# A change to a kernel

A Trainium2 kernel in Tile. Each change is traced through the code before it is run; then its result is given, and at the end why.

## The inputs

From the reference program:

~~~python
D_MODEL = 1024
BATCH = 1
SEQ = 256
DEPTH = 1
GRID_W = 64
CTX_LEN = 256
MLA_HEADS = 8
MLA_Q_RANK = 256
MLA_KV_RANK = 256
MLA_NOPE = 64
MLA_ROPE = 32
MLA_V = 64
MLA_SCALE = (MLA_NOPE + MLA_ROPE) ** -0.5
Q_BLOCK = 128
RET_HEADS = 4
RET_DK = 128
RET_DV = 128
RET_CHUNK = 128
D_FF = 2816
CONV_WIDTH = 3
ROPE_BASE = 10000.0
EPS = 1e-6
MLA_WIDTH = MLA_HEADS * MLA_V
RET_WIDTH = RET_HEADS * RET_DV
MIX_WIDTH = MLA_WIDTH + RET_WIDTH
IN_SIZES = (MLA_Q_RANK, MLA_KV_RANK, MLA_ROPE, RET_HEADS * RET_DK, RET_HEADS * RET_DK, RET_WIDTH, RET_WIDTH)
IN_SPLITS = tuple(int(v) for v in np.cumsum(IN_SIZES)[:-1])
IN_COLS = int(sum(IN_SIZES))
CHUNK = 64
D_MIX = D_MODEL
SWA_HEAD_DIM = 64
SWA_HEADS = (D_MIX // 2) // SWA_HEAD_DIM
SWA_KV_HEADS = 2
SWA_WIDTH = SWA_HEADS * SWA_HEAD_DIM
SWA_KV_WIDTH = SWA_KV_HEADS * SWA_HEAD_DIM
WINDOW = 128
WINDOW_CHUNKS = WINDOW // CHUNK
HGRN_HEAD_DIM = 128
HGRN_WIDTH = D_MIX - SWA_WIDTH
D_IN = sum(IN_SIZES_2)
MEM_LEN = 256
def setup_inputs(seed=0):
    out = dict(first_inputs(seed))
    for name, value in second_inputs(seed + 1).items():
        if name != "x":
            out[name + "_2"] = value
    return out
def setup_inputs(seed=0):
    import zlib
    import numpy as np
    out = dict(_drawn_inputs(seed))
    spreads = {}
    factors = {'g_norm1': 7.161,
     'g_q': 8.0,
     'g_kv': 8.0,
     'g_ret': 8.0,
     'g_norm2': 6.408,
     'conv_b': 6.005,
     'sinks_2': 64.0,
     'hgrn_lb_2': 5.966}
    for name, (base, spread) in spreads.items():
        noise = np.random.default_rng([zlib.crc32(name.encode()), seed]).standard_normal(out[name].shape)
        drawn = base * np.exp(spread * noise) if base else spread * noise
        out[name] = __import__('jax').numpy.asarray(drawn.astype(out[name].dtype))
    for name, factor in factors.items():
        out[name] = (out[name] * factor).astype(out[name].dtype)
    return out
~~~

## The kernel

This version passes the check below. Parts that the changes do not touch are left out, as marked.

~~~python
import math
from contextlib import ExitStack, nullcontext
import numpy as np
import concourse.bass as bass
import concourse.tile as tile
from concourse import mybir
F32 = mybir.dt.float32
F32R = mybir.dt.float32r
BF16 = mybir.dt.bfloat16
U32 = mybir.dt.uint32
AF = mybir.ActivationFunctionType
ALU = mybir.AluOpType
AX = mybir.AxisListType
PSUM = bass.MemoryType.PSUM
P = 128
T = 256
D = 1024
KD = D // P
FF = 2816
KF = FF // P
EPS = 1e-6
RET_DK = 128
LAG = 6
PR = {}
ORD = 0
NA = (1, 2)
NB = (1, 2)
WEAVE = 'DmmDmmDmmDmmEmmEmmEmmEmmFrrFrFrF'
MLA_ACT = (1, 3, 5, 7)
MLA_PRS = "VVVVVVVV"
MOD = "VAVAVAVA"
MID = 1
GPU = 4
GPN = 16
ADAX = ()
START = 'mmamaxmaaXmaacmaamCakmaamamaam'
# ... lines 37 to 42 stand in the diff
ADAP = ()
FM_COLS = {}
# ... lines 45 to 58 stand in the diff
CST = {}
_o = 0
for _n, _w in (("ident", 128), ("mcos", 64), ("msin", 64), ("rcos", 128), ("rsin", 256), ("wexp", 4),
               ("dl", 384), ("ipos", 256), ("jpos", 256)):
    CST[_n] = (_o, _o + _w)
    _o += _w
# ... lines 65 to 72 left out
def body(tc, A, out):
    nc = tc.nc
    es = ExitStack()
    with es:
        _body(nc, tc, A, out, es)
def _body(nc, tc, A, out, es):
    pool = lambda name, bufs=1, **kw: es.enter_context(tc.tile_pool(name=name, bufs=bufs, **kw))
# ... lines 80 to 82 left out
            def g(*a, **k):
                with hp(n):
                    return f(*a, **k)
# ... lines 86 to 88 left out
    ps = pool("ps", space=PSUM)
    sm = pool("sm", bufs=3)
    per = pool("per")
    def acc_tile():
        return ps.tile([P, 512], F32, tag="acc", name="acc", bufs=4)
    def tr_tile():
        return ps.tile([P, 512], F32, tag="tr", name="tr", bufs=2)
    def at_tile():
        return ps.tile([P, 512], F32, tag="at", name="at", bufs=2)
    def small(w=1, tag="sm", bufs=None):
        kw = {} if bufs is None else {"bufs": bufs}
        return sm.tile([P, w], F32, tag=f"{tag}{w}", name=f"{tag}{w}", **kw)
    fm = cp.tile([P, NFM], F32, name="fm")
    FM = lambda n, i=None: (fm[:, FM_COLS[n][0]:FM_COLS[n][1]] if i is None
                            else fm[:, FM_COLS[n][0] + i:FM_COLS[n][0] + i + 1])
    def bc_row(dst, name, a=0, b=None):
        o, e = ROW_COLS[name]
        e = e if b is None else o + b
        o = o + a
        nc.sync.dma_start(dst, A["rows"][0:1, o:e].broadcast_to([P, e - o]))
    mhalf = cp.tile([P, 8], F32, name="mhalf")
    nc.vector.memset(mhalf, -0.5)
    ones = cp.tile([P, P], F32, name="ones")
    nc.vector.memset(ones, 1.0)
    ident = cp.tile([P, P], F32, name="ident")
    nc.sync.dma_start(ident, A["cst1"][:, 0:128])
    junk = cp.tile([P, 512], BF16, name="junk")
    def finish_rstd(ss, w=1):
        r = small(w, "rs")
        nc.gpsimd.tensor_scalar(out=r, in0=ss, scalar1=EPS, scalar2=None, op0=ALU.add)
        nc.gpsimd.tensor_tensor(out=r, in0=r, in1=mhalf[:, 0:w], op=ALU.pow)
        return r
    def mean_sq(a, n, ss):
        nc.scalar.activation(junk[:, 0:a.shape[-1]], a, AF.Square, scale=n ** -0.5, accum_out=ss)
    def rstd2(ss):
        r = small(1, "rs")
        nc.gpsimd.tensor_scalar(out=r, in0=ss[:, 0:1], scalar1=ss[:, 1:2], scalar2=EPS, op0=ALU.add, op1=ALU.add)
        nc.gpsimd.tensor_tensor(out=r, in0=r, in1=mhalf[:, 0:1], op=ALU.pow)
        return r
    def rms(a, n):
        parts = [a[:, i:min(i + 512, n)] for i in range(0, n, 512)]
        ss = small(len(parts), "ss")
# ... lines 131 to 133 left out
    def split_from(h, l, src):
        nc.scalar.copy(h, src)
        nc.vector.tensor_tensor(out=l, in0=src, in1=h.bitcast(F32), op=ALU.subtract)
    def transpose_split(src, dh, dl, nblk):
        for b in range(0, nblk, 4):
            m = min(4, nblk - b)
            t = tr_tile()
            for j in range(m):
                nc.tensor.transpose(t[:, j * P:(j + 1) * P], src[:, (b + j) * P:(b + j + 1) * P], ident)
            tv = t[:, 0:m * P].rearrange("p (j n) -> p j n", j=m)
            split_from(dh[:, b:b + m, :], dl[:, b:b + m, :], tv)
    class Xt:
        def __init__(self, pl, tag, nk, n, bufs):
            self.h = pl.tile([P, nk, n], F32R, tag=tag + "h", name=tag + "h", bufs=bufs)
            self.l = pl.tile([P, nk, n], F32R, tag=tag + "l", name=tag + "l", bufs=bufs)
        def half(self, t):
            return self.h[:, :, t * P:(t + 1) * P], self.l[:, :, t * P:(t + 1) * P]
    def mm3(accs, xh, xl, wh, wl, first, last):
        n = len(accs)
        seq = [(i, f) for f in range(3) for i in range(n)]
        if last:
            seq = [(i, f) for i in range(n) for f in range(3)]
        for i, f in seq:
            nc.tensor.matmul(accs[i], lhsT=xl if f == 2 else xh, rhs=wl[i] if f == 1 else wh[i],
                             start=first and f == 0, stop=last and f == 2)
    class Weights:
# ... lines 160 to 165 left out
        def raw(self):
            return self.base.tile([P, 1024], F32, tag="raw", name="raw", bufs=self.nraw)
        def pair(self):
            n = self.n
            self.n += 1
            late = self.ext is not None and (n // self.next) % 2
            pl, tag, bufs = (self.ext, "x", self.next) if late else (self.base, "w", self.nsplit)
            return [pl.tile([P, 1024], F32R, tag=tag + c, name=tag + c, bufs=bufs) for c in "hl"]
        def unit(self, ap, nk, width, gains=None):
            n = nk * width
# ... lines 176 to 182 left out
            if gains is None:
                nc.scalar.copy(wh[:, 0:n], raw[:, 0:n])
                self.cnt += 1
                eng = nc.gpsimd if GPU and self.ext is None and self.cnt % GPU == 0 and self.cnt > GPN else nc.vector
                eng.tensor_tensor(out=wl[:, 0:n], in0=raw[:, 0:n], in1=wh[:, 0:n].bitcast(F32), op=ALU.subtract)
            else:
                for k in range(nk):
                    s = slice(k * width, (k + 1) * width)
                    nc.scalar.activation(wh[:, s], raw[:, s], AF.Copy, scale=gains[k])
                    nc.vector.scalar_tensor_tensor(out=wl[:, s], in0=raw[:, s], scalar=gains[k],
                                                   in1=wh[:, s].bitcast(F32), op0=ALU.mult,
                                                   op1=ALU.subtract)
            return wh, wl
    class Unit:
        def __init__(self, W, ap, ks, width, gain=None):
            self.W, self.ap, self.ks, self.width, self.gain = W, ap, ks, width, gain
            self.t = None
        def get(self):
            if self.t is None:
                g = None if self.gain is None else [FM(self.gain, k) for k in self.ks]
                self.t = self.W().unit(self.ap, len(self.ks), self.width, g)
            return self.t
    def gemm_fm(accs, X, u, nb):
        wh, wl = u.get()
        for j, k in enumerate(u.ks):
            for wt, xt, fl in ((wh, X.h, 0), (wh, X.l, 1), (wl, X.h, 2)):
                for b in range(nb):
                    o = j * u.width + b * P
                    nc.tensor.matmul(accs[b // 2][:, (b % 2) * T:(b % 2 + 1) * T], lhsT=wt[:, o:o + P],
                                     rhs=xt[:, k, :], start=k == 0 and fl == 0 and b % 2 == 0,
                                     stop=k == 7 and fl == 2, skip_group_check=True)
    def units_for(W, w, c0, width, K, gain=None):
        nk = max(1, min(K, 1024 // width))
        res = []
# ... lines 217 to 230 stand in the diff
    vm = [KV((P, D)) for _ in range(2)]
    A2 = per.tile([P, 8], F32, name="A2")
    B2 = per.tile([P, 8], F32, name="B2")
    XT = lambda: Xt(per, "xT", 8, T, 2)
    bct = lambda: per.tile([P, D], F32, tag="bc", name="bc", bufs=2)
    WP = Weights(pool("wp"), 5, 4)
    W = lambda: WP
    with ExitStack() as e1:
        p1 = lambda name, bufs=1: e1.enter_context(tc.tile_pool(name=name, bufs=bufs))
        s8 = p1("s8p")
        s = p1("s1")
        S8 = lambda shape=(P, 8, T), dt=F32: s8.tile(list(shape), dt, tag="s8", name="s8", bufs=4)
        S4 = lambda shape=(P, 1024), dt=F32: s.tile(list(shape), dt, tag="s4", name="s4", bufs=9)
        S2 = lambda shape=(P, 512), dt=F32: s.tile(list(shape), dt, tag="s2", name="s2", bufs=5)
        S1 = lambda shape=(P, 256), dt=F32: s.tile(list(shape), dt, tag="s1k", name="s1k", bufs=NS1)
# ... lines 246 to 250 left out
        for t in range(2):
            m = S4()
            nc.sync.dma_start(m, A["mem"][t * P:(t + 1) * P, :])
            memr.append(m)
        nc.sync.dma_start(fm, A["fm"])
# ... lines 256 to 261 left out
        def ada_unit(g, k, acc):
            raw = W().raw()
            nc.sync.dma_start(raw, A["w_ada"][k * P:(k + 1) * P, g * 1024:(g + 1) * 1024])
# ... lines 265 to 275 left out
        def ada_fm(acc, bias, dst, ns=1):
# ... lines 277 to 281 left out
            for i in range(ns):
                nc.vector.tensor_tensor(out=dst[:, 8 * i:8 * i + 8].rearrange("p (q b) -> p q b", b=2), in0=tv[:, i, :, :],
                                        in1=FM(bias).rearrange("p (q b) -> p q b", b=2), op=ALU.add)
        def ada_bc(acc, dst):
            rows = ada_rows(acc)
            for i in range(2):
# ... lines 288 to 291 left out
                d = dst[:, i * 512:(i + 1) * 512]
                nc.vector.tensor_tensor(out=d, in0=d, in1=t, op=ALU.add)
        def scale_gain(dst, sc, gname):
            nc.vector.scalar_tensor_tensor(out=dst, in0=sc, scalar=1.0, in1=FM(gname), op0=ALU.add, op1=ALU.mult)
# ... lines 296 to 299 left out
        def mem_norm():
            t = tr_tile()
            for i in range(2):
# ... lines 303 to 305 left out
                nc.tensor.matmul(t[:, i * P:(i + 1) * P], lhsT=ones, rhs=d, start=True, stop=True)
            nc.vector.tensor_copy(rmb, t[:, 0:T])
        for g in range(2):
            st = {}
            def k_step(u, i, g=g, st=st):
                if i == 0:
                    st["acc"] = [acc_tile(), acc_tile()]
                wh, wl = u.get()
                for j, k in enumerate(u.ks):
                    for wt, xt, fl in ((wh, memT_h, 0), (wh, memT_l, 1), (wl, memT_h, 2)):
                        for b in range(4):
                            nc.tensor.matmul(st["acc"][b // 2][:, (b % 2) * T:(b % 2 + 1) * T],
                                             lhsT=wt[:, j * 512 + b * P:j * 512 + (b + 1) * P],
                                             rhs=xt[:, k, :], start=k == 0 and fl == 0 and b % 2 == 0,
                                             stop=k == 7 and fl == 2, skip_group_check=True)
                if i == 3:
                    for b in range(2):
                        nc.vector.tensor_tensor(out=kTm[g][:, b * 2:b * 2 + 2, :],
                                                in0=st["acc"][b].rearrange("p (j n) -> p j n", j=2),
                                                in1=rmb.unsqueeze(1).broadcast_to([P, 2, T]), op=ALU.mult)
            for i, u in enumerate(units_for(W, A["wk_x"], g * 512, 512, 8, "g_mem")):
                mem_steps.append(lambda u=u, i=i, f=k_step: f(u, i))
        for g in range(2):
            st = {}
            def v_step(u, i, g=g, st=st):
                if i == 0:
                    st["acc"] = [acc_tile(), acc_tile()]
                for t in range(2):
                    sl = slice(t * P, (t + 1) * P)
                    gemm_unit([st["acc"][t]], (memT_h[:, :, sl], memT_l[:, :, sl]), u, 8)
                    if i == 3:
                        nc.scalar.activation(vm[t][:, g * 512:(g + 1) * 512], st["acc"][t], AF.Copy, scale=rmem[t])
            for i, u in enumerate(units_for(W, A["wv_x"], g * 512, 512, 8, "g_mem")):
# ... lines 339 to 342 left out
        def norm_T(src, dst, t):
            r = rms(src, D)
            n = S4()
            nc.scalar.activation(n, src, AF.Copy, scale=r)
            for b in range(0, 8, 4):
# ... lines 348 to 350 left out
                nc.scalar.copy(dst[:, b:b + 4, t * P:(t + 1) * P], tt.rearrange("p (j n) -> p j n", j=4))
        n_mem = n_ada = 0
        ctxr = []
        for ch in START:
# ... lines 355 to 362 left out
            elif ch == "x":
                for t in range(2):
                    nc.sync.dma_start(xr[t], A["x"][t * P:(t + 1) * P, :])
            elif ch == "c":
                for t in range(2):
                    m = S4()
                    nc.sync.dma_start(m, A["ctx"][t * P:(t + 1) * P, :])
                    ctxr.append(m)
            elif ch == "k":
                nc.sync.dma_start(c1, A["cst1"][:, 128:NC1])
            elif ch == "X":
                for t in range(2):
                    norm_T(xr[t], xnT, t)
# ... lines 376 to 381 left out
        sh1 = small(16, "sh1", 1)
        sc1 = small(16, "sc1", 1)
        ada_fm(ada0[1], "b_sc1", sc1, 2)
        ada_fm(ada0[0], "b_sh1", sh1, 2)
# ... lines 386 to 388 left out
        def mod_split(xnT, sh, sc):
            X = XT()
            for k in range(8):
                if MOD[k] == "A":
                    nc.scalar.activation(xnT[:, k, :], xnT[:, k, :], AF.Identity, scale=sc[:, k:k + 1],
                                         bias=sh[:, k:k + 1])
                else:
                    (nc.vector if MOD[k] == "V" else nc.gpsimd).tensor_scalar(
                        out=xnT[:, k, :], in0=xnT[:, k, :], scalar1=sc[:, k:k + 1], scalar2=sh[:, k:k + 1],
                        op0=ALU.mult, op1=ALU.add)
                if k % 4 == 3:
                    q = slice(k - 3, k + 1)
# ... lines 401 to 406 left out
        bc_row(rdec, "ret_decay")
        lg = cp.tile([P, 8], F32, name="lg")
        nc.scalar.activation(lg, rdec, AF.Exp)
# ... lines 410 to 417 left out
        nc.scalar.activation(wst, wst, AF.Exp)
# ... lines 419 to 426 left out
        bc_row(gt1, "b_gt1")
        bc_row(gt2, "b_gt2")
        def ada_done(g, acc):
            if g in ADAP:
                if g in (2, 5):
                    ada_bc(acc, gt1 if g == 2 else gt2)
                else:
                    ada_fm(acc, "b_sh2" if g == 3 else "b_sc2", B2 if g == 3 else A2)
            elif g in (2, 5):
                dst = gt1 if g == 2 else gt2
                for i in range(2):
                    t = tr_tile()
                    nc.tensor.matmul(t, lhsT=ones, rhs=acc[:, i * 512:(i + 1) * 512], start=True, stop=True)
                    d = dst[:, i * 512:(i + 1) * 512]
                    nc.vector.tensor_tensor(out=d, in0=d, in1=t, op=ALU.add)
# ... lines 442 to 446 left out
                nc.vector.tensor_tensor(out=B2 if g == 3 else A2, in0=t[:, 0:8], in1=FM("b_sh2" if g == 3 else "b_sc2"),
                                        op=ALU.add)
# ... lines 449 to 476 left out
        def proj(c0, width, toks, res, ticks=0):
# ... lines 478 to 585 left out
        for u in us:
            wh, wl = u.get()
            k = u.ks[0]
            for t in range(2):
                sl = slice(t * P, (t + 1) * P)
                mm3([a[:, 0:384] for a in aqq[t]], cqT_h[:, k, sl], cqT_l[:, k, sl],
                    [wh[:, 0:384], wh[:, 384:768]], [wl[:, 0:384], wl[:, 384:768]], k == 0, k == 1)
        for t in range(2):
            qtm = S4((P, 8, 96))
            for i in range(2):
                nc.scalar.activation(qtm[:, 4 * i:4 * i + 4, :], aqq[t][i][:, 0:384].rearrange("p (h e) -> p h e", h=4),
                                     AF.Copy, scale=rq_rs[t])
# ... lines 598 to 605 left out
        us = [Unit(W, A["w_ukv"][k * P:(k + 1) * P, :], [k], 1024, "g_kv") for k in range(2)]
# ... lines 607 to 618 left out
        for i in range(4):
            a = acc_tile()
            for k in range(2):
                wh, wl = wkv[k]
                sl = slice(i * P, (i + 1) * P)
                mm3([a], ckT_h[:, k, sl], ckT_l[:, k, sl], [wh[:, 512:1024]], [wl[:, 512:1024]], k == 0, k == 1)
# ... lines 625 to 627 left out
        def mla_half(t):
            ts_ = slice(t * P, (t + 1) * P)
            o = tr_tile()
            sums = small(8, "sums")
            rc = small(8, "rc")
            for hp_ in range(4):
                pTs = []
                for h in (2 * hp_, 2 * hp_ + 1):
                    sc = at_tile()
                    nc.tensor.matmul(sc, lhsT=qTa[0:96, h, ts_], rhs=kTa[h // 4][0:96, h % 4, :],
                                     start=True, stop=True)
                    mx = small(1, "mx")
                    nc.vector.tensor_reduce(out=mx, in_=sc, axis=AX.X, op=ALU.max)
                    nc.vector.tensor_scalar(out=mx, in0=mx, scalar1=-SC, scalar2=None, op0=ALU.mult)
                    pr = S2()
                    nc.scalar.activation(pr, sc, AF.Exp, scale=SC, bias=mx, accum_out=sums[:, h:h + 1])
                    nc.vector.reciprocal(rc[:, h:h + 1], sums[:, h:h + 1])
                    if MLA_PRS[h] == "A":
                        nc.scalar.activation(pr, pr, AF.Copy, scale=rc[:, h:h + 1])
                    else:
                        (nc.gpsimd if MLA_PRS[h] == "P" else nc.vector).tensor_scalar(
                            out=pr, in0=pr, scalar1=rc[:, h:h + 1], scalar2=None, op0=ALU.mult)
# ... lines 650 to 652 left out
                    pT = S2()
# ... lines 654 to 665 left out
            split_from(oX.h[:, 0:4, ts_], oX.l[:, 0:4, ts_], o.rearrange("p (j n) -> p j n", j=4))
        def d_res(accs):
            for t in range(2):
                ret_rope(accs[t], t, rkT)
            for t in range(2):
                for d, dst in ((0, kcf), (1, kcb)):
                    nc.vector.tensor_tensor(out=dst[:, t, :].rearrange("p (h e) -> p h e", h=4),
                                            in0=accs[2 + t].rearrange("p (h e) -> p h e", h=4),
                                            in1=wst[:, d, t, :].unsqueeze(2).broadcast_to([P, 4, P]), op=ALU.mult)
# ... lines 675 to 680 left out
        nc.sync.dma_start(cr[:, 0:896], A["cst1"][:, NC1:NCST1])
        ipos, jpos = cr[:, 384:640], cr[:, 640:896]
        def retention():
            for h in range(4):
                hs = slice(h * P, (h + 1) * P)
# ... lines 686 to 692 left out
                qf = S1()
                qb = S1()
                nc.scalar.activation(qf, ipos, AF.Exp, scale=lg[:, h:h + 1])
                nc.scalar.activation(qb, jpos, AF.Exp, scale=lg[:, 4 + h:5 + h])
                nc.vector.tensor_tensor(out=qf, in0=qf, in1=rqT[:, h, :], op=ALU.mult)
                nc.vector.tensor_tensor(out=qb, in0=qb, in1=rqT[:, h, :], op=ALU.mult)
                ds_ = S2((P, 384))
                nc.scalar.activation(ds_, cr[:, 0:384], AF.Copy, scale=nlb[:, h:h + 1])
                nc.vector.scalar_tensor_tensor(out=ds_, in0=cr[:, 0:384], scalar=lg[:, h:h + 1], in1=ds_,
                                               op0=ALU.mult, op1=ALU.min)
                nc.scalar.activation(ds_, ds_, AF.Exp)
# ... lines 704 to 707 left out
                aw = S2((P, 2, T))
# ... lines 709 to 714 left out
                for t in range(2):
                    ts_ = slice(t * P, (t + 1) * P)
                    y = yps[t][:, hs]
                    nc.tensor.matmul(y, lhsT=qf[:, ts_], rhs=sts[:, 0:P], start=True, stop=False)
                    nc.tensor.matmul(y, lhsT=qb[:, ts_], rhs=sts[:, P:2 * P], start=False, stop=False)
                    nc.tensor.matmul(y, lhsT=aw[:, 0, ts_], rhs=vx[:, 0, hs], start=False, stop=False)
                    nc.tensor.matmul(y, lhsT=aw[:, 1, ts_], rhs=vx[:, 1, hs], start=False, stop=True)
                    bn = small(6, "bn", 4)
# ... lines 723 to 726 left out
        rmv = [small(8, "rmv", 2) for _ in range(2)]
        def ret_finish(t):
            rs = small(4, "grs", 2)
            nc.gpsimd.tensor_scalar(out=rs, in0=rmv[t].rearrange("p (h s) -> p h s", s=2)[:, :, 1], scalar1=EPS * RET_DK,
                                    scalar2=None, op0=ALU.add)
# ... lines 732 to 734 left out
            nc.vector.tensor_tensor(out=gv, in0=gv, in1=rs.unsqueeze(2).broadcast_to([P, 4, P]), op=ALU.mult)
            for h in range(4):
                hs = slice(h * P, (h + 1) * P)
                nc.vector.scalar_tensor_tensor(out=g[:, hs], in0=yps[t][:, hs], scalar=rmv[t][:, 2 * h:2 * h + 1],
                                               in1=g[:, hs], op0=ALU.subtract, op1=ALU.mult)
# ... lines 740 to 743 left out
        gret = S2()
        bc_row(gret, "g_ret")
# ... lines 746 to 752 left out
        wout_units = units_for(W, A["w_out"], 0, 1024, 8)
        def w_out_first():
            for u in wout_units[0:4]:
                for t in range(2):
                    if not oaccs[t]:
                        oaccs[t] += [acc_tile(), acc_tile()]
                    gemm_unit(oaccs[t], oX.half(t), u, 8)
# ... lines 760 to 775 left out
    WP.extend(pool("wx", reuse_waits="tile"), 4)
    s2 = pool("s2", reuse_waits="tile")
    G4 = lambda shape=(P, 1024), dt=F32: s2.tile(list(shape), dt, tag="g4", name="g4", bufs=NG4)
    S2 = lambda shape=(P, 512), dt=F32: s2.tile(list(shape), dt, tag="t2", name="t2", bufs=NT2)
    c2 = s2.tile([P, NCST2], F32, name="c2")
    nc.sync.dma_start(c2, A["cst2"])
    C2 = lambda n: c2[:, CST2[n][0]:CST2[n][1]]
    shared = {}
    def once(name, f):
        if name not in shared:
            shared[name] = f()
        return shared[name]
    def drive(gens, lag):
        g0, g1 = gens
        n = 0
        live0 = live1 = True
        while live0 or live1:
            if live0:
                live0 = next(g0, "end") != "end"
            n += 1
            if live1 and (n > lag or not live0):
# ... lines 797 to 804 stand in the diff
    h2 = XT()
    def normed(x):
        r = rms(x, D)
        xn = G4()
        nc.scalar.activation(xn[:, 0:512], x[:, 0:512], AF.Copy, scale=r)
        nc.vector.tensor_scalar(out=xn[:, 512:1024], in0=x[:, 512:1024], scalar1=r, scalar2=None, op0=ALU.mult)
        return xn
    def seg1(t):
        accs = oaccs[t] or [acc_tile(), acc_tile()]
        for u in wout_units[n_out:]:
            gemm_unit(accs, oX.half(t), u, 8)
            yield
        for i in range(2):
            c = slice(i * 512, (i + 1) * 512)
            tmp = S2()
            nc.vector.tensor_tensor(out=tmp, in0=accs[i], in1=gt1[:, c], op=ALU.mult)
            nc.vector.tensor_tensor(out=xr[t][:, c], in0=xr[t][:, c], in1=tmp, op=ALU.add)
        xn = normed(xr[t])
        for b in range(0, 8, 4):
# ... lines 824 to 826 left out
            hf = S2()
            for j in range(4):
                js, a, o = slice(j * P, (j + 1) * P), A2[:, b + j:b + j + 1], B2[:, b + j:b + j + 1]
                if j % 2:
                    nc.scalar.activation(hf[:, js], tt[:, js], AF.Identity, scale=a, bias=o)
                else:
                    nc.vector.tensor_scalar(out=hf[:, js], in0=tt[:, js], scalar1=a, scalar2=o, op0=ALU.mult,
                                            op1=ALU.add)
            sl = (slice(None), slice(b, b + 4), slice(t * P, (t + 1) * P))
            split_from(h2.h[sl], h2.l[sl], hf.rearrange("p (j n) -> p j n", j=4))
        yield
        for part in range(2):
            a, = yield from gemm(up0_units[part], h2.half(t), 8, 1)
            u0 = once(f"u0{part}", lambda: G4((P, 2, 512)))
            nc.scalar.copy(u0[:, t, :], a)
    drive([seg1(0), seg1(1)], LAG)
    def conv_block(acc, f, dst):
        nc.scalar.activation(dst, acc, AF.Identity, scale=FM("conv1", f), bias=FM("conv_b", f))
        nc.vector.scalar_tensor_tensor(out=dst[:, 1:T], in0=acc[:, 0:T - 1], scalar=FM("conv0", f),
                                       in1=dst[:, 1:T], op0=ALU.mult, op1=ALU.add)
        nc.vector.scalar_tensor_tensor(out=dst[:, 0:T - 1], in0=acc[:, 1:T], scalar=FM("conv2", f),
                                       in1=dst[:, 0:T - 1], op0=ALU.mult, op1=ALU.add)
    def ffn_up(g):
        width = 512 if g < 5 else 256
        nb = width // P
        ya = G4((P, 4, T))
        yg = G4((P, 4, T))
        for part, dst in ((0, ya), (1, yg)):
# ... lines 855 to 860 left out
            for u in units_for(W, A["w_up"], part * FF + g * 512, width, 8) if g else ():
                gemm_fm(accs, h2, u, nb)
            for b in range(nb):
                conv_block(accs[b // 2][:, (b % 2) * T:(b % 2 + 1) * T], part * KF + g * 4 + b, dst[:, b, :])
        nc.scalar.activation(yg[:, 0:nb, :], yg[:, 0:nb, :], AF.Silu)
        nc.vector.tensor_tensor(out=ya[:, 0:nb, :], in0=ya[:, 0:nb, :], in1=yg[:, 0:nb, :], op=ALU.mult)
        hh = G4((P, 4, T), F32R)
        hl = G4((P, 4, T), F32R)
        split_from(hh[:, 0:nb, :], hl[:, 0:nb, :], ya[:, 0:nb, :])
        return hh, hl
    def ffn_down(u, t, hT, accs):
        k = u.ks[0]
        hh, hl = hT[k // 4]
        sl = slice(t * P, (t + 1) * P)
        wh, wl = u.get()
        mm3(accs, hh[:, k % 4, sl], hl[:, k % 4, sl], [wh[:, 0:512], wh[:, 512:1024]],
            [wl[:, 0:512], wl[:, 512:1024]], k == 0, k == KF - 1)
    wdown_units = units_for(W, A["w_down"], 0, 1024, KF)
    hT1 = []
    for g in range(6):
        hT1.append(ffn_up(g))
        if g == 0:
            dacc = [[acc_tile(), acc_tile()] for _ in range(2)]
        if 1 <= g < 5:
            for u in wdown_units[4 * g - 4:4 * g]:
# ... lines 886 to 894 stand in the diff
        "up": [units_for(W, A["w_up2"], g * 512, 512 if g < 5 else 256, 8, "g_ffn_pre") for g in range(6)],
        "down": units_for(W, A["w_down2"], 0, 1024, KF),
    }
    bcs = {}
    def bc_once(name):
        if name not in bcs:
# ... lines 901 to 906 stand in the diff
    bc_row(snk, "sinks")
    nc.vector.tensor_scalar(out=snk, in0=snk, scalar1=8.0, scalar2=None, op0=ALU.mult)
    lbd = cp.tile([P, 8], F32, name="lbd")
    l0, l1 = FM("lb0"), FM("lb1")
    lmx = cp.tile([P, 4], F32, name="lmx")
    nc.vector.tensor_tensor(out=lmx, in0=l0, in1=l1, op=ALU.max)
    nc.vector.tensor_tensor(out=lbd[:, 0:4], in0=l0, in1=lmx, op=ALU.subtract)
    nc.vector.tensor_tensor(out=lbd[:, 4:8], in0=l1, in1=lmx, op=ALU.subtract)
    nc.scalar.activation(lbd, lbd, AF.Exp)
    nc.vector.tensor_tensor(out=lmx, in0=lbd[:, 0:4], in1=lbd[:, 4:8], op=ALU.add)
# ... lines 917 to 920 left out
    nc.vector.tensor_scalar(out=lbm, in0=lb, scalar1=-1.0, scalar2=1.0, op0=ALU.mult, op1=ALU.add)
    ATs = s2.tile([P, 512], F32, name="ATs")
    nc.gpsimd.memset(ATs, 0.0)
    def pair():
        g4 = G4()
        return g4[:, 0:512], g4[:, 512:1024]
    @prio("pn")
    def post_norm(t, accs, gname, last=False):
        g = bc_once(gname)
        ss = small(2, "ss")
        gy = []
        for i in range(2):
            mean_sq(accs[i], D, ss[:, i:i + 1])
            tmp = S2()
            nc.vector.tensor_tensor(out=tmp, in0=accs[i], in1=g[:, i * 512:(i + 1) * 512], op=ALU.mult)
            gy.append(tmp)
        r = rstd2(ss)
        for i in range(2):
            c = slice(i * 512, (i + 1) * 512)
            nc.vector.scalar_tensor_tensor(out=xr[t][:, c], in0=gy[i], scalar=r, in1=xr[t][:, c], op0=ALU.mult,
                                           op1=ALU.add)
            if last:
                nc.sync.dma_start(out[t * P:(t + 1) * P, c], xr[t][:, c])
    def state():
        a, b = G4(), G4()
# ... lines 946 to 948 left out
    def hgrn1(t, qh, fh):
        sig, f = pair()
        qf, kf = pair()
        tt = tr_tile()
        for h in range(4):
            nc.tensor.transpose(tt[:, h * P:(h + 1) * P], qh[:, h * P:(h + 1) * P], ident)
        nc.scalar.activation(sig, tt, AF.Sigmoid)
        nc.vector.scalar_tensor_tensor(out=qf, in0=tt, scalar=128.0 ** -0.5, in1=sig, op0=ALU.mult, op1=ALU.mult)
        tt = tr_tile()
        for h in range(4):
            nc.tensor.transpose(tt[:, h * P:(h + 1) * P], fh[:, h * P:(h + 1) * P], ident)
        nc.scalar.activation(f, tt, AF.Sigmoid)
        for h in range(4):
            hs = slice(h * P, (h + 1) * P)
# ... lines 963 to 992 stand in the diff
        Sst = once("state", state)[0]
        at = at_tile()
        for h in range(4):
            hs = slice(h * P, (h + 1) * P)
            nc.tensor.matmul(at[:, hs], lhsT=ks[:, hs], rhs=qs[:, hs], start=True, stop=True)
        nc.vector.copy_predicated(ATs.rearrange("p (h n) -> p h n", h=4),
                                  C2("causal").bitcast(U32).unsqueeze(1).broadcast_to([P, 4, P]),
                                  at.rearrange("p (h n) -> p h n", h=4))
        tt = tr_tile()
        for h in range(4):
            hs = slice(h * P, (h + 1) * P)
            nc.tensor.transpose(tt[:, hs], kd[:, hs], ident)
        kdT, yh = pair()
        nc.scalar.copy(kdT, tt)
        for c in range(2):
# ... lines 1008 to 1011 left out
            for h in range(4):
                hs = slice(h * P, (h + 1) * P)
                nc.tensor.matmul(kv[:, hs], lhsT=kdT[64 * c:64 * c + 64, hs], rhs=ih[64 * c:64 * c + 64, hs],
# ... lines 1015 to 1017 left out
            else:
                for h in range(4):
                    hs = slice(h * P, (h + 1) * P)
                    nc.vector.scalar_tensor_tensor(out=Sst[cg][:, hs], in0=Sst[cg - 1][:, hs],
                                                   scalar=decs[:, 2 * h + c:2 * h + c + 1], in1=kv[:, hs],
                                                   op0=ALU.mult, op1=ALU.add)
        o = at_tile()
        for h in range(4):
            hs = slice(h * P, (h + 1) * P)
            for c in range(2):
                cg = 2 * t + c
                cs = slice(64 * c, 64 * c + 64)
                cols = slice(h * P + 64 * c, h * P + 64 * c + 64)
                nc.tensor.matmul(o[cs, hs], lhsT=ATs[cs, cols], rhs=ih[cs, hs], start=True, stop=cg == 0)
                if cg:
                    nc.tensor.matmul(o[cs, hs], lhsT=qi[:, cols], rhs=Sst[cg - 1][:, hs], start=False, stop=True)
        sq = S2()
        nc.scalar.activation(sq, o, AF.Square, scale=128.0 ** -0.5)
        ss = small(4, "hss")
        nc.vector.tensor_reduce(out=ss, in_=sq.rearrange("p (h n) -> p h n", h=4), axis=AX.X, op=ALU.add)
        r = finish_rstd(ss, 4)
        nc.vector.tensor_tensor(out=yh.rearrange("p (h n) -> p h n", h=4), in0=o.rearrange("p (h n) -> p h n", h=4),
                                in1=r.unsqueeze(2).broadcast_to([P, 4, P]), op=ALU.mult)
        return yh
    @prio("h3")
    def hgrn3(t, yh, gh):
        ts_ = slice(t * P, (t + 1) * P)
        nc.vector.tensor_tensor(out=yh, in0=yh, in1=gh, op=ALU.mult)
        yX = once("yX", XT)
        transpose_split(yh, yX.h[:, 4:8, ts_], yX.l[:, 4:8, ts_], 4)
    @prio("swa")
    def swa(t, qa, ka):
        kTs, vas = once("state", state)[1:]
        ts_ = slice(t * P, (t + 1) * P)
        tt = tr_tile()
        for h in range(4):
            nc.tensor.transpose(tt[:, h * P:(h + 1) * P], qa[:, h * P:(h + 1) * P], ident)
# ... lines 1055 to 1057 left out
        nc.tensor.transpose(tt[:, 0:P], ka[:, 0:P], ident)
        nc.vector.tensor_copy(kTs[:, ts_], tt[:, 0:P])
        nc.vector.tensor_copy(vas[:, t, :], ka[:, P:2 * P])
        nk = P * (t + 1)
        hb = 512 // nk
        sums = small(8, "sums")
        rc = small(8, "rc")
        mx = small(8, "mxs", 2)
        sA = 8.0 ** -1
        ops = at_tile()
        for g0 in range(0, 4, hb):
            pTs = []
            for g in (g0, g0 + 4):
                sc = tr_tile()
                pr_ = slice(64 * (g // 4), 64 * (g // 4) + 64)
# ... lines 1073 to 1076 left out
                sb = S2((P, 516))
                sbv = sb[:, 0:hb * (nk + 1)].rearrange("p (j n) -> p j n", j=hb)
                nc.gpsimd.tensor_copy(sbv[:, :, nk], snk[:, g:g + hb])
                nc.vector.tensor_tensor(out=sbv[:, :, 0:nk], in0=sc.rearrange("p (j n) -> p j n", j=hb),
                                        in1=C2("swa")[:, T - nk:T].unsqueeze(1).broadcast_to([P, hb, nk]),
                                        op=ALU.add)
                hs = slice(g, g + hb)
                nc.vector.tensor_reduce(out=mx[:, hs], in_=sbv, axis=AX.X, op=ALU.max)
                nc.vector.tensor_scalar(out=mx[:, hs], in0=mx[:, hs], scalar1=-sA, scalar2=None, op0=ALU.mult)
                for j in range(hb):
                    nc.scalar.activation(sbv[:, j, :], sbv[:, j, :], AF.Exp, scale=sA, bias=mx[:, g + j:g + j + 1],
                                         accum_out=sums[:, g + j:g + j + 1])
                nc.vector.reciprocal(rc[:, hs], sums[:, hs])
                nc.vector.tensor_tensor(out=sbv[:, :, 0:nk], in0=sbv[:, :, 0:nk],
                                        in1=rc[:, hs].unsqueeze(2).broadcast_to([P, hb, nk]), op=ALU.mult)
# ... lines 1092 to 1096 left out
                pT = S2((P, 516))
# ... lines 1098 to 1106 left out
        yX = once("yX", XT)
        split_from(yX.h[:, 0:4, ts_], yX.l[:, 0:4, ts_], ops.rearrange("p (j n) -> p j n", j=4))
    def xattn(t, accs, r):
        ts_ = slice(t * P, (t + 1) * P)
        qx = G4()
        for i in range(2):
            nc.scalar.copy(qx[:, i * 512:(i + 1) * 512], accs[i])
        qxT = G4((P, 8, P))
# ... lines 1115 to 1119 left out
        scl = small(1, "scl", 2)
        nc.vector.tensor_scalar(out=scl, in0=r, scalar1=1.0 / 16.0, scalar2=None, op0=ALU.mult)
        yield
        sums = small(4, "xsum")
        mx = small(4, "xmx")
        rc = small(4, "xrc")
        oxX = once("oxX", XT)
        for g in range(2):
            gs = slice(2 * g, 2 * g + 2)
# ... lines 1129 to 1136 left out
            pr = S2()
            prv = pr.rearrange("p (j n) -> p j n", j=2)
            for j in range(2):
                hd = 2 * g + j
                nc.scalar.activation(prv[:, j, :], sc[:, j * T:(j + 1) * T], AF.Exp, scale=scl,
                                     bias=mx[:, hd:hd + 1], accum_out=sums[:, hd:hd + 1])
            nc.vector.reciprocal(rc[:, gs], sums[:, gs])
            nc.vector.tensor_tensor(out=prv, in0=prv, in1=rc[:, gs].unsqueeze(2).broadcast_to([P, 2, T]), op=ALU.mult)
# ... lines 1145 to 1147 left out
            pT = S2()
            nc.vector.tensor_copy(pT, pt)
            o = at_tile()
            for j in range(2):
                for e in range(2):
                    f = (2 * g + j) * T + e * P
                    for c in range(2):
                        nc.tensor.matmul(o[:, (2 * j + e) * P:(2 * j + e + 1) * P], lhsT=vm[c][:, f:f + P],
                                         rhs=pT[:, (2 * j + c) * P:(2 * j + c + 1) * P], start=c == 0, stop=c == 1)
# ... lines 1157 to 1162 stand in the diff
        for u in wdown_units[16:]:
# ... lines 1164 to 1179 stand in the diff
        r = small(1, "rf")
        nc.gpsimd.tensor_tensor(out=r, in0=r1, in1=r1, op=ALU.mult)
        nc.gpsimd.tensor_scalar(out=r, in0=ss[1][:, 0:1], scalar1=ss[1][:, 1:2], scalar2=r, op0=ALU.add, op1=ALU.mult)
        r = finish_rstd(r)
        nc.gpsimd.tensor_tensor(out=r, in0=r, in1=r1, op=ALU.mult)
        nc.scalar.activation(xr[t], gx, AF.Copy, scale=r1)
# ... lines 1186 to 1192 stand in the diff
                zs = list(pair())
            z = zs.pop(0)[:, 0:w]
            if name == "gh":
                sg = S2()
                nc.scalar.activation(sg, a, AF.Sigmoid, scale=r)
                nc.vector.scalar_tensor_tensor(out=z, in0=a, scalar=r, in1=sg, op0=ALU.mult, op1=ALU.mult)
                nc.vector.tensor_tensor(out=z.rearrange("p (h n) -> p h n", h=4),
                                        in0=z.rearrange("p (h n) -> p h n", h=4),
                                        in1=onb.unsqueeze(1).broadcast_to([P, 4, P]), op=ALU.mult)
# ... lines 1202 to 1214 stand in the diff
        transpose_split(xr[t], u2.h[:, :, ts_], u2.l[:, :, ts_], 8)
        r = rms(xr[t], D)
        yield
        accs = yield from gemm(ones_w2["wq"], u2.half(t), 8, 2)
        yield from xattn(t, accs, r)
        accs = yield from gemm(ones_w2["wo"], shared["oxX"].half(t), 8, 2)
        post_norm(t, accs, "g_x_post")
        u3 = once("u3", XT)
        xn = normed(xr[t])
        transpose_split(xn, u3.h[:, :, ts_], u3.l[:, :, ts_], 8)
        yield
        ag, = yield from gemm(ones_w2["gate"][0], u3.half(t), 8, 1)
        sg = S2()
        nc.scalar.activation(sg, ag, AF.Silu)
        au, = yield from gemm(ones_w2["up"][0], u3.half(t), 8, 1)
        nc.vector.tensor_tensor(out=sg, in0=au, in1=sg, op=ALU.mult)
        hh, hl = once("hT20", lambda: (KV((P, 4, T), F32R), KV((P, 4, T), F32R)))
        transpose_split(sg, hh[:, :, ts_], hl[:, :, ts_], 4)
    drive([seg2(0), seg2(1)], LAG)
    u3 = shared["u3"]
    hT2 = [shared["hT20"]]
    dacc = [[acc_tile(), acc_tile()] for _ in range(2)]
    down = ones_w2["down"]
    for g in range(1, 6):
        nb = 4 if g < 5 else 2
        sg = G4()
        for part, mk, us in ((0, tr_tile, ones_w2["gate"][g]), (1, at_tile, ones_w2["up"][g])):
            accs = [mk() for _ in range(nb // 2)]
            for u in us:
                gemm_fm(accs, u3, u, nb)
            for i in range(nb // 2):
                c = slice(i * 512, (i + 1) * 512)
# ... lines 1247 to 1250 left out
        mk = KV if g < 2 else G4
# ... lines 1252 to 1258 left out
    for t in range(2):
        for u in down[16:]:
            ffn_down(u, t, hT2, dacc[t])
        post_norm(t, dacc[t], "g_ffn_post", True)
def _constants():
# ... lines 1264 to 1277 left out
    i = np.broadcast_to(np.arange(T)[None, :], (P, T))
# ... lines 1279 to 1291 left out
def _layout(I):
# ... lines 1293 to 1295 left out
    cw = g("conv_w")[0]
    fm = {"c": g("c"), "c_ctx": g("c_ctx"), "g_norm1": g("g_norm1"), "g_norm2": g("g_norm2"), "g_q": g("g_q"),
          "g_kv": g("g_kv"), "conv0": cw[0], "conv1": cw[1], "conv2": cw[2], "conv_b": g("conv_b"),
          "g_mem": g("g_mem_2"), "g_mix_pre": g("g_mix_pre_2"), "g_x_pre": g("g_x_pre_2"),
          "g_ffn_pre": g("g_ffn_pre_2"), "lb0": lb[0], "lb1": lb[1], "b_sh1": g("b_ada")[0, 0:1024], "b_sc1": g("b_ada")[0, 1024:2048],
          "b_sh2": g("b_ada")[0, 3072:4096], "b_sc2": g("b_ada")[0, 4096:5120]}
# ... lines 1302 to 1308 stand in the diff
    w_in2 = np.concatenate([qa, w_in2[:, 512:]], 1)
    w_out2 = g("w_out_2")[0]
    w_out2 = np.concatenate([w_out2[:512].reshape(8, 64, D)[order].reshape(512, D), w_out2[512:]], 0)
    ukv = g("w_ukv")[0].reshape(256, 8, 2, 64).transpose(0, 2, 1, 3).reshape(256, 1024)
    c1, c2 = _constants()
    arrays = {
# ... lines 1315 to 1317 left out
        "x": g("x")[0], "ctx": g("ctx")[0], "mem": g("mem_2")[0], "w_ada": g("w_ada")[0], "w_in": g("w_in")[0],
        "w_uq": g("w_uq")[0], "w_ukv": ukv, "w_out": g("w_out")[0], "w_up": g("w_up")[0], "w_down": g("w_down")[0],
        "w_in_2": w_in2, "w_out_2": w_out2, "wq_x": g("wq_x_2")[0], "wk_x": g("wk_x_2")[0], "wv_x": g("wv_x_2")[0],
# ... lines 1321 to 1337 left out
~~~

## The check

Each version is built for the chip and then run in the instruction-level simulator with its race detector on. The run must end, and the outputs must be finite and agree with the reference within bounds. A version can fail by a data race, a semaphore race, a deadlock, NaN or inf, wrong values, a read of memory that it has not written, or a refusal by the build. The simulator fills memory that was never written with NaN and refuses most reads of bytes that still belong to an earlier tile. Tile gives a tile its slot at its first write; tiles of one tag take their slots in the order in which the code first writes them, while other ready work may be reordered; a deadlock over slots is found when the kernel is built.

## Change 1, to the kernel above

~~~diff
--- before.py
+++ after.py
@@ -37,6 +37,9 @@
 TAILM = 1
 NT2 = 4
 NS1 = 3
+ZORD = ("qh", "fh", "ka", "qa", "ih", "gh")
+WOREV = 0
+NLE = 1
 NG4 = 10
 TICKS = {'C': 0, 'AB': 1, 'D': 3, 'E': 3, 'F': 8}
 ADAQ = (2, 4, 3, 5)
@@ -45,14 +48,14 @@
 _o = 0
 for _n, _w in (("c", 8), ("c_ctx", 8), ("g_norm1", 8), ("g_norm2", 8), ("g_q", 2), ("g_kv", 2),
                ("conv0", 44), ("conv1", 44), ("conv2", 44), ("conv_b", 44), ("g_mem", 8),
-               ("g_mix_pre", 8), ("g_x_pre", 8), ("g_ffn_pre", 8), ("lb0", 4), ("lb1", 4), ("b_sh1", 8), ("b_sc1", 8), ("b_sh2", 8), ("b_sc2", 8)):
+               ("g_x_pre", 8), ("g_ffn_pre", 8), ("lb0", 4), ("lb1", 4), ("b_sh1", 8), ("b_sc1", 8), ("b_sh2", 8), ("b_sc2", 8)):
     FM_COLS[_n] = (_o, _o + _w)
     _o += _w
 NFM = _o
 ROW_COLS = {}
 _o = 0
 for _n, _w in (("g_ret", 512), ("onorm", 128), ("sinks", 8), ("ret_decay", 8), ("g_final", 1024),
-               ("g_mix_post", 1024), ("g_x_post", 1024), ("g_ffn_post", 1024), ("b_gt1", 1024), ("b_gt2", 1024)):
+               ("g_mix_post", 1024), ("g_x_post", 1024), ("g_ffn_post", 1024), ("g_mix_pre", 1024), ("b_gt1", 1024), ("b_gt2", 1024)):
     ROW_COLS[_n] = (_o, _o + _w)
     _o += _w
 NROW = _o
@@ -217,14 +220,15 @@
         for k in range(0, K, nk):
             res.append(Unit(W, w[k * P:(k + nk) * P, c0:c0 + width], list(range(k, k + nk)), width, gain))
         return res
-    def gemm_unit(accs, xs, u, K):
+    def gemm_unit(accs, xs, u, K, first=0, last=None):
+        last = K - 1 if last is None else last
         wh, wl = u.get()
         for j, k in enumerate(u.ks):
             o = j * u.width
             step = u.width if u.width <= 512 else 512
             whs = [wh[:, o + i:o + i + step] for i in range(0, u.width, step)]
             wls = [wl[:, o + i:o + i + step] for i in range(0, u.width, step)]
-            mm3(accs, xs[0][:, k, :], xs[1][:, k, :], whs, wls, k == 0, k == K - 1)
+            mm3(accs, xs[0][:, k, :], xs[1][:, k, :], whs, wls, k == first, k == last)
     xr = [per.tile([P, D], F32, name=f"xr{t}") for t in range(2)]
     KV = lambda shape, dt=F32: per.tile(list(shape), dt, tag="kv", name="kv", bufs=4)
     kTm = [KV((P, 4, T)) for _ in range(2)]
@@ -797,8 +801,9 @@
                 live1 = next(g1, "end") != "end"
     def gemm(units, xs, K, nacc, width=512):
         accs = [acc_tile() for _ in range(nacc)]
+        ks = [k for u in units for k in u.ks]
         for u in units:
-            gemm_unit([a[:, 0:width] for a in accs], xs, u, K)
+            gemm_unit([a[:, 0:width] for a in accs], xs, u, K, ks[0], ks[-1])
             yield
         return accs
     up0_units = [units_for(W, A["w_up"], part * FF, 512, 8) for part in range(2)]
@@ -886,9 +891,9 @@
                 for t in range(2):
                     ffn_down(u, t, hT1, dacc[t])
     ones_w2 = {
-        "w_in": [units_for(W, A["w_in_2"], c0, w, 8, "g_mix_pre")
+        "w_in": [units_for(W, A["w_in_2"], c0, w, 8)
                  for c0, w in ((0, 512), (512, 256), (768, 512), (1280, 512), (1792, 512), (2304, 512))],
-        "w_out": units_for(W, A["w_out_2"], 0, 1024, 8),
+        "w_out": units_for(W, A["w_out_2"], 0, 1024, 8)[::-1 if WOREV else 1],
         "wq": units_for(W, A["wq_x"], 0, 1024, 8, "g_x_pre"),
         "wo": units_for(W, A["wo_x"], 0, 1024, 8),
         "gate": [units_for(W, A["w_gate"], g * 512, 512 if g < 5 else 256, 8, "g_ffn_pre") for g in range(6)],
@@ -901,6 +906,9 @@
             bcs[name] = bct()
             bc_row(bcs[name], name)
         return bcs[name]
+    chunk1 = s2.tile([P, 512], F32, name="chunk1")
+    nc.gpsimd.memset(chunk1, 1.0)
+    nc.gpsimd.memset(chunk1.rearrange("p (c n) -> p c n", n=64)[:, :, 0:1], 0.0)
     onb = s2.tile([P, P], F32, name="onb")
     bc_row(onb, "onorm")
     snk = s2.tile([P, 8], F32, name="snk")
@@ -963,30 +971,34 @@
             nc.vector.tensor_scalar(out=f[:, hs], in0=f[:, hs], scalar1=lbm[:, h:h + 1], scalar2=lb[:, h:h + 1],
                                     op0=ALU.mult, op1=ALU.add)
         nc.vector.tensor_scalar(out=kf, in0=f, scalar1=-1.0, scalar2=1.0, op0=ALU.mult, op1=ALU.add)
-        nc.scalar.activation(f, f, AF.Ln)
+        if NLE:
+            ld = nc.scalar.preload_act_table_set("natural_log_exp_and_others")
+            tc.keep_in_program_order(ld)
+            with tc.issue_after(ld.ins):
+                nc.scalar.activation(f, f, AF.Ln)
+        else:
+            nc.scalar.activation(f, f, AF.Ln)
         b, d1 = pair()
-        for c in range(8):
-            cs = slice(64 * c, 64 * c + 64)
-            nc.vector.tensor_tensor_scan(out=b[:, cs], data0=ones[:, 0:64], data1=f[:, cs], initial=0.0,
-                                         op0=ALU.mult, op1=ALU.add)
+        nc.vector.tensor_tensor_scan(out=b, data0=chunk1, data1=f, initial=0.0, op0=ALU.mult, op1=ALU.add)
         bv = b.rearrange("p (c n) -> p c n", n=64)
         d1v = d1.rearrange("p (c n) -> p c n", n=64)
-        nc.vector.tensor_tensor(out=d1v, in0=bv, in1=bv[:, :, 31:32].broadcast_to([P, 8, 64]), op=ALU.subtract)
         qs, ks = pair()
         qi, kd = pair()
+        nc.vector.tensor_tensor(out=d1v, in0=bv, in1=bv[:, :, 31:32].broadcast_to([P, 8, 64]), op=ALU.subtract)
+        e = small(24, "hge", 1)
+        nc.vector.tensor_tensor(out=e[:, 0:8], in0=bv[:, :, 63], in1=bv[:, :, 31], op=ALU.subtract)
+        nc.vector.tensor_copy(e[:, 8:16], bv[:, :, 31])
+        nc.vector.tensor_copy(e[:, 16:24], bv[:, :, 63])
         nc.scalar.activation(qs, d1, AF.Exp)
+        nc.scalar.activation(ks, d1, AF.Exp, scale=-1.0)
+        nc.scalar.activation(e, e, AF.Exp)
         nc.vector.tensor_tensor(out=qs, in0=qs, in1=qf, op=ALU.mult)
-        nc.scalar.activation(ks, d1, AF.Exp, scale=-1.0)
         nc.vector.tensor_tensor(out=ks, in0=ks, in1=kf, op=ALU.mult)
-        nc.vector.tensor_tensor(out=d1v, in0=bv[:, :, 63:64].broadcast_to([P, 8, 64]), in1=bv, op=ALU.subtract)
-        nc.scalar.activation(qi, b, AF.Exp)
-        decs = small(8, "decs", 2)
-        nc.vector.tensor_copy(decs.rearrange("p (h c) -> p h c", h=4),
-                              qi.rearrange("p (h c n) -> p h c n", h=4, c=2)[:, :, :, 63])
-        nc.vector.tensor_tensor(out=qi, in0=qi, in1=qf, op=ALU.mult)
-        nc.scalar.activation(kd, d1, AF.Exp)
-        nc.vector.tensor_tensor(out=kd, in0=kd, in1=kf, op=ALU.mult)
-        return qs, ks, qi, kd, decs
+        for dst, src, o in ((kd, ks, 0), (qi, qs, 8)):
+            nc.vector.tensor_tensor(out=dst.rearrange("p (c n) -> p c n", n=64),
+                                    in0=src.rearrange("p (c n) -> p c n", n=64),
+                                    in1=e[:, o:o + 8].unsqueeze(2).broadcast_to([P, 8, 64]), op=ALU.mult)
+        return qs, ks, qi, kd, e[:, 16:24]
     @prio("h2")
     def hgrn2(t, ih, parts):
         qs, ks, qi, kd, decs = parts
@@ -1157,6 +1169,11 @@
             split_from(oxX.h[:, 4 * g:4 * g + 4, ts_], oxX.l[:, 4 * g:4 * g + 4, ts_],
                        o.rearrange("p (j n) -> p j n", j=4))
             yield
+    def gain_prod():
+        gg = G4()
+        bc_row(gg, "g_mix_pre")
+        nc.gpsimd.tensor_tensor(out=gg, in0=gg, in1=bc_once("g_final"), op=ALU.mult)
+        return gg
     def seg2(t):
         ts_ = slice(t * P, (t + 1) * P)
         accs = dacc[t]
@@ -1164,16 +1181,20 @@
             ffn_down(u, t, hT1, accs)
             yield
         g = bc_once("g_final")
+        gg = once("gg", gain_prod)
         gx = G4()
         u1 = once("u1", XT)
         ss = [small(2, "ss"), small(2, "ss")]
         for i in range(2):
             c = slice(i * 512, (i + 1) * 512)
-            tmp = S2()
+            tmp, u = S2(), S2()
             nc.vector.tensor_tensor(out=tmp, in0=accs[i], in1=gt2[:, c], op=ALU.mult)
             nc.vector.tensor_tensor(out=xr[t][:, c], in0=xr[t][:, c], in1=tmp, op=ALU.add)
+            nc.vector.tensor_tensor(out=u, in0=xr[t][:, c], in1=gg[:, c], op=ALU.mult)
+            transpose_split(u, u1.h[:, 4 * i:4 * i + 4, ts_], u1.l[:, 4 * i:4 * i + 4, ts_], 4)
+        for i in range(2):
+            c = slice(i * 512, (i + 1) * 512)
             nc.vector.tensor_tensor(out=gx[:, c], in0=xr[t][:, c], in1=g[:, c], op=ALU.mult)
-            transpose_split(gx[:, c], u1.h[:, 4 * i:4 * i + 4, ts_], u1.l[:, 4 * i:4 * i + 4, ts_], 4)
             mean_sq(xr[t][:, c], D, ss[0][:, i:i + 1])
             mean_sq(gx[:, c], D, ss[1][:, i:i + 1])
         r1 = rstd2(ss[0])
@@ -1186,7 +1207,8 @@
         yield
         Z, zs = {}, []
         gi = ones_w2["w_in"]
-        for i, name in ((2, "qh"), (3, "fh"), (1, "ka"), (0, "qa"), (4, "ih"), (5, "gh")):
+        for name in ZORD:
+            i = ("qa", "ka", "qh", "fh", "ih", "gh").index(name)
             w = 256 if name == "ka" else 512
             a, = yield from gemm(gi[i], u1.half(t), 8, 1, w)
             if not zs:
@@ -1202,13 +1224,14 @@
             else:
                 nc.scalar.activation(z, a[:, 0:w], AF.Copy, scale=r)
             Z[name] = z
-            if name == "fh":
+            if name in ("qh", "fh") and "qh" in Z and "fh" in Z:
                 parts = hgrn1(t, Z["qh"], Z["fh"])
-            if name == "qa":
+            if name in ("qa", "ka") and "qa" in Z and "ka" in Z:
                 swa(t, Z["qa"], Z["ka"])
             if name == "ih":
                 yh = hgrn2(t, Z["ih"], parts)
-        hgrn3(t, yh, Z["gh"])
+            if name in ("ih", "gh") and "ih" in Z and "gh" in Z:
+                hgrn3(t, yh, Z["gh"])
         accs = yield from gemm(ones_w2["w_out"], shared["yX"].half(t), 8, 2)
         post_norm(t, accs, "g_mix_post")
         u2 = once("u2", XT)
@@ -1302,7 +1325,7 @@
     order = np.array([0, 4, 1, 5, 2, 6, 3, 7])
     rows = {"g_ret": g("g_ret"), "onorm": g("hgrn_onorm_2"), "sinks": g("sinks_2"),
             "ret_decay": g("ret_decay"), "g_final": g("g_final"), "g_mix_post": g("g_mix_post_2"),
-            "g_x_post": g("g_x_post_2"), "g_ffn_post": g("g_ffn_post_2"), "b_gt1": g("b_ada")[0, 2048:3072],
+            "g_x_post": g("g_x_post_2"), "g_ffn_post": g("g_ffn_post_2"), "g_mix_pre": g("g_mix_pre_2"), "b_gt1": g("b_ada")[0, 2048:3072],
             "b_gt2": g("b_ada")[0, 5120:6144]}
     w_in2 = g("w_in_2")[0]
     qa = w_in2[:, :512].reshape(D, 8, 64)[:, order].reshape(D, 512)
~~~

### Trace

1. Hunks in order.
 - Constants: `ZORD`, `WOREV = 0`, `NLE = 1` are added.
 - `FM_COLS` loses `g_mix_pre` (8 columns); `ROW_COLS` gains it (1024 columns).
 - `gemm_unit` takes `first` and `last`; `gemm` passes `ks[0]`, `ks[-1]`.
 - `ones_w2["w_in"]` loses its gain; `w_out` gets a slice with step 1.
 - `chunk1` is a new [P, 512] F32 tile in `s2` with two gpsimd memsets.
 - `hgrn1`: a table preload before `Ln`; one scan of 512 in place of eight of 64; a new tile `e = small(24, "hge", 1)`, tag `hge24`, one buffer; `decs` (two buffers) goes; `kd` and `qi` are now products with `e`.
 - `gain_prod` makes a shared G4 `gg`; `seg2` transposes `u = xr*gg` and computes `gx` later.
 - The Z loop follows `ZORD`, with conditional calls to `hgrn1`, `swa`, `hgrn3`.
 - `rows` gains `g_mix_pre`.

2. Does any use of `FM("g_mix_pre")` survive? The only printed one was the gain argument in `"w_in"`, now gone. The row is read by `bc_row(gg, "g_mix_pre")`, and `rows` now holds that name. The loops that pack `fm` and `rows` are left out. On the printed lines the names match.

3. Accumulation flags. For 512-wide units, `ks` over the units is 0..7, so `first=0`, `last=7`, as before. For width 256, nk=4, two units, again 0..7. With `WOREV = 0` the slice `[::1]` keeps w_out in order. Direct calls such as `gemm_unit(oaccs[t], oX.half(t), u, 8)` get `first=0` and `last=7`. Start and stop flags are unchanged.

4. Where does the gain go mathematically? Before, the transposed operand was `gx = xr*g_final` and the weights carried g_mix_pre. Now `u = xr*gg`, `gg = g_mix_pre*g_final`, and the weights are plain. The product over D is the same. `gx` still feeds `mean_sq` and `nc.scalar.activation(xr[t], gx, AF.Copy, scale=r1)`. In `gain_prod` the DMA writes `gg` before the gpsimd multiply reads it; both operands lie in SBUF, so GpSimd may use them.

5. The scan. `chunk1` is 1.0 except at column 0 of each 64. State = data0*state + data1, so at columns 0, 64, ..., 448 the state becomes f alone. First chunk: b[0]=f[0]; chunk 3: b[192]=f[192]; last: b[448]=f[448]. This equals eight scans from 0.0. Both memsets are written before the first scan, and the strided one follows on the same tile, a dependency that Tile tracks.

6. The products. `ks` = exp(b31-b)*kf. Times e[0:8]=exp(b63-b31) it gives exp(b63-b)*kf, the old `kd`. `qs` = exp(b-b31)*qf times e[8:16]=exp(b31) gives exp(b)*qf, the old `qi`. The returned `e[:, 16:24]` is exp(b63) at index 2h+c, which matches `decs[:, 2 * h + c:2 * h + c + 1]`. All 24 columns of `e` are written before its Exp. The values hold.

7. The table preload. `Ln` comes after `ld` by `issue_after`, and the set has both Exp and Ln; the Trainium skill says `natural_log_exp_and_others` holds both. Exp afterwards in that set is valid. Nothing here changes an operand.

8. Lifetime of `e`. It has one buffer: `small(w, tag, bufs)` receives 1. It is first written in `hgrn1(t)` and last read through `decs` in `hgrn2(t)`. Do the two `t` overlap in code order? Count the yields of `seg2`.
 - `wdown_units` has 22 units of width 1024, so `[16:]` gives steps 1 to 6.
 - Step 7 ends at the plain `yield` after the norms.
 - qh: 4 units, steps 8-11. fh: steps 12-15.
 - Step 16 begins with fh's epilogue and `hgrn1`, then ka's first unit; ka takes steps 16-17.
 - qa: 18-21. Step 22 begins with `swa`; ih: 22-25.
 - Step 26 begins with `hgrn2`.

9. `drive` calls `next(g0)`, raises n, and calls `next(g1)` if `n > lag`, with LAG = 6. So g1's step m runs at n = m+6. `hgrn1(1)` is at n = 22; `hgrn2(0)` is at n = 26. In code order: `hgrn1(0)` at 16, `hgrn1(1)` at 22, `hgrn2(0)` at 26, `hgrn2(1)` at 32. Two `e` tiles are therefore alive at once, with one slot. The removed `decs` had two.

10. Is that only a delay, since other ready work may be reordered past the blocked write? The first write of e(1), `nc.vector.tensor_tensor(out=e[:, 0:8], ...)`, needs e(0) released, which needs the last read of `decs` in `hgrn2(0)`, the `scalar_tensor_tensor` with `scalar=decs[...]` and `in1=kv`. `kv` comes from `nc.tensor.matmul(kv[:, hs], lhsT=kdT[...], ...)`, so `kdT` of t=0 must be written. That is `kdT, yh = pair()`, a new G4 tile of tag `g4`, first written by `nc.scalar.copy(kdT, tt)`.

11. Which `g4` tiles come before that in first-write order? In `hgrn1(1)`, `qi, kd = pair()` is one G4 tile. Its first write is now the loop line with `dst` = kd and `in1=e[:, o:o + 8]`, so it reads e(1) after its Exp. By code order this write (n = 22) precedes the write of `kdT` for t=0 (n = 26), both in tag `g4`. Tiles of one tag are first written in code order. The chain is:
 - kdT(0) waits for the first write of the qi/kd(1) tile;
 - that reads e(1), which waits for the single `hge24` slot;
 - the slot waits for `hgrn2(0)` to read `decs`;
 - that waits for `kv`, and so for kdT(0).
 It is a closed cycle. Free `g4` slots do not help, since the order, not the count, holds kdT(0) back.

12. Could a branch skip the `decs` read for t=0? With c = 1, cg = 1, the `else` arm uses `Sst[cg - 1]`; the condition lines before it are left out, but cg = 1 needs the previous state, and scalar `decs` belongs to that arm. Even if only cg = 1 reads it, its `kv` needs kdT(0). The cycle stands.

13. The remaining places. `tmp, u = S2(), S2()` takes two of four `t2` slots; each dies within its trip. `gg` is held from n = 7 until n = 13 by the second half's reads and takes one more `g4` slot in that span. Z pairs: `hgrn3` is called once, on gh, because ih comes first in `ZORD`; `hgrn1` is called once on fh and `swa` once on qa. These close.

14. Weighing. The arithmetic, flags and operand rules hold. The one-slot `e`, alive across the two interleaved halves, closes a cycle with the `g4` order whichever ready work runs first. It should be met when the kernel is built, before any value is compared. The forecast is a slot deadlock.

Verdict before the run: it deadlocks (chance of passing: 7 in 100).

### Result

The version deadlocked.

~~~text
DeadlockException: Deadlock detected!
Tile bc_7982 (needed by I-7983, InstDMACopy from kernel.py::111) is waiting for a slot of tag 'bc' (without tag= or offset=, a tile's tag is its name) of pool 'per' (bufs=2); all of that tag's slots are held by bc_5565, bc_6093.
Tile wh_5358 (needed by I-5361, InstTensorCopy from kernel.py::187) is waiting for a slot of tag 'wh' (without tag= or offset=, a tile's tag is its name) of pool 'wp' (bufs=4); all of that tag's slots are held by wh_4982, wh_5046, wh_5070, wh_5091.
Tile hge24_5021 (needed by I-5022, InstTensorTensor from kernel.py::989) is waiting for a slot of tag 'hge24' (without tag= or offset=, a tile's tag is its name) of pool 'sm' (bufs=1); all of that tag's slots are held by hge24_4766.
Tile acc_5318 (needed by I-5319, InstMatmult from kernel.py::160) is waiting for a slot of tag 'acc' (without tag= or offset=, a tile's tag is its name) of pool 'ps' (bufs=4); all of that tag's slots are held by acc_4980, acc_5032, acc_5083, acc_5159.
Tile raw_5497 (needed by I-5500, InstDMACopy from kernel.py::182) is waiting for a slot of tag 'raw' (without tag= or offset=, a tile's tag is its name) of pool 'wp' (bufs=5); all of that tag's slots are held by raw_5357, raw_5375, raw_5393, raw_5461, raw_5479.
Tile xh_5480 (needed by I-5483, InstTensorCopy from kernel.py::187) is waiting for a slot of tag 'xh' (without tag= or offset=, a tile's tag is its name) of pool 'wx' (bufs=4); all of that tag's slots are held by xh_5161, xh_5179, xh_5197, xh_5326.
If the tiles on a line above must be live at the same time, raise bufs= for their tag or give some of them another tag.
  line 1357, in kernel: with _tile.TileContext(nc) as tc:
~~~

## Trying a fix

Steps 8 to 12 of the trace found this fault. `hge24_5021` is the second half's `e`, asked for by `I-5022`, its first write; `hge24_4766` is the first half's and holds the only slot, bufs=1. The tag needs two slots, as the removed `decs` had.

~~~diff
--- before.py
+++ after.py
@@ -986,5 +986,5 @@
         qi, kd = pair()
         nc.vector.tensor_tensor(out=d1v, in0=bv, in1=bv[:, :, 31:32].broadcast_to([P, 8, 64]), op=ALU.subtract)
-        e = small(24, "hge", 1)
+        e = small(24, "hge", 2)
         nc.vector.tensor_tensor(out=e[:, 0:8], in0=bv[:, :, 63], in1=bv[:, :, 31], op=ALU.subtract)
         nc.vector.tensor_copy(e[:, 8:16], bv[:, :, 31])
~~~

With two slots, e(1) can be written while e(0) waits for `hgrn2(0)`, so the qi/kd tile no longer holds back kdT(0). Only two halves call `hgrn1`, so two slots cover every `e`. The patch adds 24 floats, 96 bytes a partition before padding, to `sm`. Remaining risks are that space, beside the new `chunk1`, and a fault hidden behind the first, perhaps in `g4` or the preload. Both look small. Chance of passing: 85 in 100.

The patched version was refused by the build.

~~~text
ValueError: Not enough space for pool "s1" with 54.53125 kb per partition, max_allocated=0 in MemoryType.SB. There was 54.5 kb per partition left
  Pool allocated at kernel.py:243
  line 1358, in kernel: body(tc, aps, out)
  line 79, in body: with es:
~~~

### A second try, on top of the first

The first cause stands: two slots are right for the value that `hgrn2` reads, but the patch fell short on space. Pool `s1` needs 54.53125 kb per partition and 54.5 kb were left, 32 bytes too few. The second `e` slot added 24 * 4 = 96 bytes to `sm`, so the failing version had 64 bytes to spare. Only columns 16:24 of `e` outlive `hgrn1`; the other 16 are last read in its closing loop. A repair has to give two slots to those eight columns alone. With `e` as 16 columns in one slot (64 bytes) and `decs` as eight columns in two (64 bytes), `sm` takes 128 bytes where the failing version took 96. That adds 32 bytes and leaves 32. `decs` takes its Exp straight from `bv[:, :, 63]`, so no copy is needed.

~~~diff
--- before.py
+++ after.py
@@ -986,8 +986,9 @@
         qi, kd = pair()
         nc.vector.tensor_tensor(out=d1v, in0=bv, in1=bv[:, :, 31:32].broadcast_to([P, 8, 64]), op=ALU.subtract)
-        e = small(24, "hge", 2)
+        e = small(16, "hge", 1)
         nc.vector.tensor_tensor(out=e[:, 0:8], in0=bv[:, :, 63], in1=bv[:, :, 31], op=ALU.subtract)
         nc.vector.tensor_copy(e[:, 8:16], bv[:, :, 31])
-        nc.vector.tensor_copy(e[:, 16:24], bv[:, :, 63])
+        decs = small(8, "decs", 2)
+        nc.scalar.activation(decs, bv[:, :, 63], AF.Exp)
         nc.scalar.activation(qs, d1, AF.Exp)
         nc.scalar.activation(ks, d1, AF.Exp, scale=-1.0)
@@ -999,5 +1000,5 @@
                                     in0=src.rearrange("p (c n) -> p c n", n=64),
                                     in1=e[:, o:o + 8].unsqueeze(2).broadcast_to([P, 8, 64]), op=ALU.mult)
-        return qs, ks, qi, kd, e[:, 16:24]
+        return qs, ks, qi, kd, decs
     @prio("h2")
     def hgrn2(t, ih, parts):
~~~

The total falls 64 bytes below the refused version, against an excess of 32. The single `e` slot is now freed inside `hgrn1(0)` by the kd and qi products, which wait for nothing in `hgrn2`; `decs` has a slot for each half, so the cycle stays open. The values are the same exp(b63). Pool `s2` also loses 32 bytes, with its slack partly on left-out lines, and a later fault may still be hidden. Passing is likely. Chance of passing: 88 in 100.

The patched version passed the check.

The pass confirms that one `e` slot and two `decs` slots break the cycle and fit; the patched version was not run on a chip. It cures the fault with no added order and gives up only the Exp shared by all 24 columns. Copying `e[:, 16:24]` into a two-slot `decs` should also do, though it was not run, but by the same count takes the last 32 bytes. The first try's "Both look small" was false for space: that patch was 32 bytes over. The second try's "has to give two slots to those eight columns alone" was too strict: 32 bytes saved elsewhere in the pools open with `s1` would also have made room for the first patch.

## Why change 1 failed

The deciding rule is the stated slot rule: a tile takes its slot at its first write, and tiles of one tag are first written in code order. The kernel before the change kept this value in `small(8, "decs", 2)`, a slot for each half. The repair then met a second rule: the pools open at once share one space per partition, so a slot added to `sm` is taken from what is left for `s1`.

On a chip. The build stops while the instructions are being ordered, so no program exists and nothing reaches a chip.

The trace in hindsight. Steps 8 to 11 decided it, and their counts hold. Step 11's link through `kdT` is valid, but an earlier one exists: the `z` pair of ih(0), from `zs = list(pair())`, is also a `g4` tile first written after kd/qi of t=1, and `hgrn2(0)` needs it. The message prints no `g4` wait, so that link stays inferred.

Step 12 argued around left-out lines. The patched version keeps the scan, the gain move, the table preload and the `kd` and `qi` products, and together they meet the check. The trace named no second fault, and the runs showed none hidden behind the first; the refusal for space came from the first patch.

To carry over. When a tile returned by one stage of two interleaved generators gets a single slot, count the drive steps from its first write to its last read against the lag, and check whether its consumer needs another tag's tile that is first written after one which depends on the second copy. Before adding a slot, add up its bytes; where space is short, one way to save is to give the slot only to the columns that live that long.
